# A change to a kernel

A Trainium2 kernel in Tile. Each change is traced through the code before it is run; then its result is given, and at the end why.

## The inputs

From the reference program:

~~~python
D_MODEL = 1024
BATCH = 1
SEQ = 1024
DEPTH = 1
GRID_W = 64
WIN_H_MAX = 8
WIN_W = 16
ATTN_HEADS = 8
ATTN_HEAD_DIM = 64
ATTN_WIDTH = ATTN_HEADS * ATTN_HEAD_DIM
DN_HEADS = 4
DN_HEAD_DIM = 128
DN_WIDTH = DN_HEADS * DN_HEAD_DIM
DN_CONV = 5
DN_CHUNK = 64
D_MIX = ATTN_WIDTH + DN_WIDTH
IN_COLS = 3 * ATTN_WIDTH + 4 * DN_WIDTH + 4 * DN_HEADS
N_GROUPS = 8
EXPERTS_PER_GROUP = 8
N_EXPERTS = N_GROUPS * EXPERTS_PER_GROUP
TOP_K_IN_GROUP = 2
D_EXPERT = D_MODEL // 4
MOE_BLOCK = 256
EPS = 1e-6
kernel_name = 'hybrid_na_gdn_hmoe_block'
_drawn_inputs = setup_inputs
def setup_inputs(seed: int = 0) -> dict:
    key = jax.random.key(seed)
    ks = jax.random.split(key, 24)
    f32 = jnp.float32
    nrm = lambda k, shape, s: jax.random.normal(k, shape, f32) * s
    gain = lambda k, shape: 1.0 + 0.01 * jax.random.normal(k, shape, f32)
    L = DEPTH
    dt = jnp.exp(jax.random.uniform(ks[9], (L, 2, DN_HEADS), f32, np.log(1e-3), np.log(1e-1)))
    return {
        'x': nrm(ks[0], (BATCH, SEQ, D_MODEL), 1.0),
        'ln1_g': gain(ks[1], (L, D_MODEL)),
        'w_in': nrm(ks[2], (L, D_MODEL, IN_COLS), D_MODEL ** -0.5),
        'attn_q_norm_g': gain(ks[3], (L, ATTN_HEAD_DIM)),
        'attn_k_norm_g': gain(ks[4], (L, ATTN_HEAD_DIM)),
        'attn_rpb': nrm(ks[5], (L, ATTN_HEADS, 2 * WIN_H_MAX - 1, 2 * WIN_W - 1), 0.1),
        'attn_out_norm_g': gain(ks[6], (L, ATTN_WIDTH)),
        'dn_conv_w': nrm(ks[7], (L, DN_CONV, 3 * DN_WIDTH), DN_CONV ** -0.5),
        'dn_a_log': jnp.log(jax.random.uniform(ks[8], (L, 2, DN_HEADS), f32, 1.0, 16.0)),
        'dn_dt_bias': dt + jnp.log(-jnp.expm1(-dt)),
        'dn_out_norm_g': gain(ks[10], (L, DN_HEAD_DIM)),
        'w_out': nrm(ks[11], (L, D_MIX, D_MODEL), D_MIX ** -0.5),
        'ln2_g': gain(ks[12], (L, D_MODEL)),
        'router_group_w': nrm(ks[13], (L, D_MODEL, N_GROUPS), D_MODEL ** -0.5),
        'router_group_b': nrm(ks[14], (L, N_GROUPS), 0.01),
        'router_expert_w': nrm(ks[15], (L, D_MODEL, N_EXPERTS), D_MODEL ** -0.5),
        'router_expert_b': nrm(ks[16], (L, N_EXPERTS), 0.01),
        'expert_w_gate': nrm(ks[17], (L, N_EXPERTS, D_MODEL, D_EXPERT), D_MODEL ** -0.5),
        'expert_w_up': nrm(ks[18], (L, N_EXPERTS, D_MODEL, D_EXPERT), D_MODEL ** -0.5),
        'expert_w_down': nrm(ks[19], (L, N_EXPERTS, D_EXPERT, D_MODEL), D_EXPERT ** -0.5),
    }
def setup_inputs(seed=0):
    import zlib
    import numpy as np
    out = dict(_drawn_inputs(seed))
    spreads = {}
    factors = {'ln1_g': 3.419,
     'attn_q_norm_g': 5.32,
     'attn_k_norm_g': 5.974,
     'attn_out_norm_g': 5.575,
     'dn_out_norm_g': 6.419,
     'ln2_g': 4.292,
     'router_group_b': 5.399,
     'router_expert_b': 6.69}
    for name, (base, spread) in spreads.items():
        noise = np.random.default_rng([zlib.crc32(name.encode()), seed]).standard_normal(out[name].shape)
        drawn = base * np.exp(spread * noise) if base else spread * noise
        out[name] = __import__('jax').numpy.asarray(drawn.astype(out[name].dtype))
    for name, factor in factors.items():
        out[name] = (out[name] * factor).astype(out[name].dtype)
    return out
~~~

## The kernel

This version passes the check below. Parts that the changes do not touch are left out, as marked.

~~~python
from contextlib import ExitStack
import concourse.bass as bass
import concourse.tile as tile
from concourse import mybir
from concourse.masks import make_identity
from concourse._compat import with_exitstack
F32 = mybir.dt.float32
F32R = mybir.dt.float32r
I32 = mybir.dt.int32
U32 = mybir.dt.uint32
AF = mybir.ActivationFunctionType
OP = mybir.AluOpType
BF16 = mybir.dt.bfloat16
AX = mybir.AxisListType
PSUM = bass.MemoryType.PSUM
DRAM = bass.MemoryType.DRAM
P = 128
S = 1024
D = 1024
NT = S // P
NK = D // P
AH, AD = 8, 64
DH, DD = 4, 128
CH = 64
NCH = S // CH
EPS = 1e-6
NEG = -1.0e30
CAP = 64
OOB = 65536.0
MW = 12
KC0 = (0, 8, 24, 32)
@with_exitstack
def tile_layer(ctx, tc, a, out, dbg=None):
    nc = tc.nc
    pe, act, dve, pool, sp = nc.tensor, nc.scalar, nc.vector, nc.gpsimd, nc.sync
    def dump(name, t):
        if dbg and name in dbg:
            sp.dma_start(dbg[name], t)
    cst = ctx.enter_context(tc.tile_pool(name="cst", bufs=1))
    dram = ctx.enter_context(tc.tile_pool(name="scr", bufs=1, space=DRAM))
    ident = cst.tile([P, P], F32, name="ident")
    make_identity(nc, ident)
    mhalf = cst.tile([P, 32], F32, name="mhalf")
    pool.memset(mhalf, -0.5)
    def rsqrt(dst, src):
        n = src.shape[1]
        pool.tensor_tensor(dst, src, mhalf[:, :n], op=OP.pow)
    mix = ExitStack()
    psF = mix.enter_context(tc.tile_pool(name="psF", bufs=3, space=PSUM))
    prj = ExitStack()
    hpool = prj.enter_context(tc.tile_pool(name="hpool", bufs=1))
    h_hi = hpool.tile([P, NK, S], F32R, name="h_hi")
    h_lo = hpool.tile([P, NK, S], F32R, name="h_lo")
    lng = ExitStack()
    dnp = lng.enter_context(tc.tile_pool(name="dnp", bufs=1, side="right"))
    qkT = dnp.tile([P, 2, DH, S], F32, name="qkT")
    wpl = prj.enter_context(tc.tile_pool(name="wpl", bufs=2))
    psP = ExitStack()
    psB = psP.enter_context(tc.tile_pool(name="psB", bufs=5, space=PSUM, side="right"))
    def load_split(src, cols):
        hi = wpl.tile([P, NK, 256], F32R, name="w_hi")[:, :, :cols]
        lo = wpl.tile([P, NK, 256], F32R, name="w_lo")[:, :, :cols]
        for k in range(0, NK, 2):
            raw = wpl.tile([P, 2, 256], F32, name="w_raw")[:, :, :cols]
            sp.dma_start(raw, src[:, k:k + 2])
            act.activation(hi[:, k:k + 2], raw, AF.Copy)
            dve.tensor_sub(lo[:, k:k + 2], raw, hi[:, k:k + 2].bitcast(F32))
        return hi, lo
    def mm3(dst, st, mv):
        n = len(st)
        for i in range(n):
            (sh, sl), (mh, ml) = st[i], mv[i]
            pe.matmul(dst, sh, mh, start=(i == 0), stop=False)
            pe.matmul(dst, sh, ml, start=False, stop=False)
            pe.matmul(dst, sl, mh, start=False, stop=(i == n - 1))
    e0 = ExitStack()
    xp = e0.enter_context(tc.tile_pool(name="xp", bufs=8, side="right"))
    xs = e0.enter_context(tc.tile_pool(name="xs", bufs=2, side="right"))
    ln1 = cst.tile([P, NK], F32, name="ln1")
    ss = cst.tile([P, 3, NT], F32, name="ss")
    hn = []
    for t in range(NT):
        xt = xp.tile([P, D], F32, name="xt")
        (sp if t % 2 == 0 else act).dma_start(xt, a["x"][t * P:(t + 1) * P, :])
        if t == 3:
            act.dma_start(ln1, a["ln1"])
        hn.append(xt)
    for t in range(NT):
        xt = hn[t]
        sq = xs.tile([P, D], F32, name="sq")
# ... lines 91 to 97 left out
        if t % 4 == 3:
            t0 = t - 3
            for k in range(NK):
                pt = psB.tile([P, 4, P], F32, name="pB")
# ... lines 102 to 106 left out
                dve.scalar_tensor_tensor(h_lo[:, k, t0 * P:(t0 + 4) * P], pf, ln1[:, k:k + 1], hi.bitcast(F32),
                                         op0=OP.mult, op1=OP.subtract)
    e0.close()
    onesm = cst.tile([P, P], F32, name="onesm")
    pool.memset(onesm, 1.0)
    blk = dnp.tile([P, 2, 64], F32, name="blk")
# ... lines 113 to 115 left out
    sel = dnp.tile([P, 2, P], F32, name="sel")
# ... lines 117 to 119 left out
    tri = dnp.tile([P, 2, 64], F32, name="tri")
# ... lines 121 to 125 left out
    i64 = dnp.tile([P, 64], F32, name="i64")
    dve.tensor_copy(i64[0:64, :], ident[0:64, 0:64])
    dve.tensor_copy(i64[64:128, :], ident[64:128, 64:128])
    ag = dnp.tile([P, 2, DH], F32, name="ag")
# ... lines 130 to 132 left out
    convw = dnp.tile([P, 12, 5], F32, name="convw")
    act.dma_start(convw, a["convw"])
    qkg = cst.tile([P, 2], F32, name="qkg")
# ... lines 136 to 138 left out
    cv = dnw.enter_context(tc.tile_pool(name="cv", bufs=2))
    nat = dnw.enter_context(tc.tile_pool(name="nat", bufs=2))
    dabT = cv.tile([64, S], F32, name="acc")
    whi, wlo = load_split(a["w_dab"], 64)
    for n in range(2):
        pd = psF.tile([P, 512], F32, name="pA")
# ... lines 145 to 148 left out
    gt = dnp.tile([P, 10, NCH, DH], F32, name="gt")
    X, T1, T2, BETA, G, GC, EGC, DL, C1, C2 = (gt[:, i] for i in range(10))
    egl = dnp.tile([P, 2, NCH, DH], F32, name="egl")
    nE = dnp.tile([P, NCH, DH], F32, name="nE")
    def gates():
        pg = psB.tile([P, 512], F32, name="pB")
# ... lines 155 to 181 left out
        pc = psB.tile([P, 512], F32, name="pB")
# ... lines 183 to 193 left out
    k_d = dram.tile([S, DH, DD], F32, name="k_d")
    v_d = dram.tile([S, DH, DD], F32, name="v_d")
    SA_d = dram.tile([P, NCH, DH, 2, CH], F32, name="SA_d")
    kq = cst.tile([P, 4, NT, DH], F32, name="kq")
    cq = cst.tile([P, 3, NT, DH], F32, name="cq")
    KSS, QSS, NK1, RK = (kq[:, i] for i in range(4))
    def dn_mm(m, wsp):
        whi, wlo = (v[:, :, (m % 2) * P:(m % 2) * P + P] for v in wsp)
        raw = cv.tile([P, S + 4], F32, name="raw")
        pool.memset(raw[:, 0:2], 0.0)
        pool.memset(raw[:, S + 2:S + 4], 0.0)
        for n in range(2):
            pd = psF.tile([P, 512], F32, name="pA")
            mm3(pd, [(whi[:, k, :], wlo[:, k, :]) for k in range(NK)],
                [(h_hi[:, k, n * 512:(n + 1) * 512], h_lo[:, k, n * 512:(n + 1) * 512]) for k in range(NK)])
            act.activation(raw[:, 2 + n * 512:2 + (n + 1) * 512], pd, AF.Copy)
        return raw
    def dn_conv(m, raw):
        sec, h = divmod(m, 4)
        acc = cv.tile([P, S], F32, name="acc")
        act.activation(acc, raw[:, 0:S], AF.Copy, scale=convw[:, m, 0:1])
        for t in range(1, 5):
            dve.scalar_tensor_tensor(acc, raw[:, t:t + S], convw[:, m, t:t + 1], acc, op0=OP.mult, op1=OP.add)
        dst = qkT[:, sec, h, :] if sec < 2 else acc
        act.activation(dst, acc, AF.Silu)
        return dst
    def dn_turn(m, dst):
        sec, h = divmod(m, 4)
        for t in range(0, NT, 4):
            pt = psB.tile([P, 4, P], F32, name="pB")
            for j in range(4):
                pe.transpose(pt[:, j, :], dst[:, (t + j) * P:(t + j + 1) * P], ident)
            if sec < 2:
                sq = nat.tile([P, 4, P], F32, name="sq")
                act.activation(sq, pt, AF.Square)
                dve.tensor_reduce((KSS, QSS)[sec][:, t:t + 4, h], sq, axis=AX.X, op=OP.add)
            if sec != 1:
                nt = nat.tile([P, 4, P], F32, name="nt")
# ... lines 232 to 237 left out
    dcp = dec.enter_context(tc.tile_pool(name="dcp", bufs=1, side="right"))
    dc2 = dec.enter_context(tc.tile_pool(name="dc2", bufs=2, side="right"))
    de = dcp.tile([P, NCH, DH, CH], F32, name="de")
    def decay(n):
        dg = dc2.tile([P, 8, CH], F32, name="dg")
        gcb = GC[:, n:n + 2, :].rearrange("p n h -> p (n h)")[:, :, None].to_broadcast([P, 8, CH])
        pool.tensor_tensor(dg, i64[:, None, :].to_broadcast([P, 8, CH]), gcb, op=OP.mult)
        pr = psB.tile([P, 8, CH], F32, name="pB")
# ... lines 246 to 254 left out
    def norms():
# ... lines 256 to 259 left out
        prk = psB.tile([P, 512], F32, name="pB")
# ... lines 261 to 268 left out
    def chunk_mats(n):
        dve.tensor_tensor(de[:, n:n + 2], de[:, n:n + 2], C1[:, n:n + 2, :, None].to_broadcast([P, 2, DH, CH]), op=OP.mult)
        cm = dc2.tile([P, 2, DH, 2, CH], F32, name="cm")
        for j in range(2):
            pG = psB.tile([P, DH, 2, CH], F32, name="pB")
            for hh in range(DH):
                for d in range(2):
                    c0 = step(d, n + j) * CH
                    pe.matmul(pG[d * 64:(d + 1) * 64, hh], qkT[:, 0, hh, c0:c0 + CH], qkT[:, :, hh, c0:c0 + CH],
                              start=True, stop=True)
            dve.tensor_tensor(cm[:, j], pG, de[:, n + j, :, None, :].to_broadcast([P, DH, 2, CH]), op=OP.mult)
        pool.dma_start(SA_d[:, n:n + 2], cm)
# ... lines 281 to 303 left out
    dn_turn(11, last)
    dec.close()
    dnw.close()
    npool = prj.enter_context(tc.tile_pool(name="npool", bufs=2, reuse_waits="tile"))
    z_d = dram.tile([S, DH * DD], F32, name="z_d")
    av_d = dram.tile([S, AH * AD], F32, name="av_d")
    q_d = dram.tile([2, P, 2, 2, 2, S // 2], F32, name="q_d")
    kk_d = dram.tile([2, P, 2, 2, S], F32, name="kk_d")
    border = (2, 3, 0, 1, 6, 4, 7, 5)
    def nat_mm(tp, wsp):
        pd = psF.tile([P, 2, 256], F32, name="pA")
        for j in range(2):
            tk = slice((2 * tp + j) * P, (2 * tp + j + 1) * P)
            mm3(pd[:, j], [(h_hi[:, k, tk], h_lo[:, k, tk]) for k in range(NK)],
                [(wsp[0][:, k, :], wsp[1][:, k, :]) for k in range(NK)])
        return pd
    def nat_out(b, tp, pd):
        kind, half = divmod(b, 2)
        ev = npool.tile([P, 2, 256], F32, name="ev")
        act.activation(ev, pd, AF.Copy)
        dst = (z_d, av_d)[kind][tp * 256:(tp + 1) * 256, half * 256:(half + 1) * 256]
        act.dma_start(dst.rearrange("(j p) c -> p j c", p=P), ev)
    def nat_norm(pd):
        pv = pd.rearrange("p j (h e) -> p (j h) e", e=AD)
        qn = npool.tile([P, 8, AD], F32, name="qn")
        rs = npool.tile([P, 3, 8], F32, name="rsn")
        act.activation(qn, pv, AF.Square)
        dve.tensor_reduce(rs[:, 0], qn, axis=AX.X, op=OP.add)
        dve.tensor_scalar(rs[:, 1], rs[:, 0], 1.0 / AD, EPS, op0=OP.mult, op1=OP.add)
        rsqrt(rs[:, 2], rs[:, 1])
        dve.tensor_tensor(qn, pv, rs[:, 2, :, None].to_broadcast([P, 8, AD]), op=OP.mult)
        return qn
    def nat_turn(b, tp, qn):
        kind, half = divmod(b, 2)
        pt = psF.tile([P, 2, 2, P], F32, name="pA")
        for j in range(2):
            for c in range(2):
                dst = pt[:, c, j]
                if kind == 2:
                    dst = pt[:, c].rearrange("p j t -> p (j t)").rearrange("p (w r x) -> p r w x", w=4, r=4)[:, 2 * j:2 * j + 2]
                pe.transpose(dst, qn[:, j * 4 + c * 2:j * 4 + c * 2 + 2].rearrange("p h e -> p (h e)"), ident)
        gain = qkg[:, kind - 2:kind - 1]
        pf = pt.rearrange("p c j t -> p c (j t)")
        ev = npool.tile([P, 2, 2, 256], F32, name="ev2")
        act.activation(ev[:, 0].bitcast(F32R), pf, AF.Copy, scale=gain)
        dve.scalar_tensor_tensor(ev[:, 1], pf, gain, ev[:, 0], op0=OP.mult, op1=OP.subtract)
        if kind == 3:
            pool.dma_start(kk_d[half].rearrange("p i c t -> p (i c) t")[:, :, tp * 256:(tp + 1) * 256],
                           ev.rearrange("p i c t -> p (i c) t"))
        else:
            dst = q_d[half, :, tp // 2].rearrange("p i c (w y) -> p (i c w) y", w=4)
            pool.dma_start(dst[:, :, tp % 2 * 64:tp % 2 * 64 + 64], ev.rearrange("p i c (w y) -> p (i c w) y", w=4))
    ws = {b: load_split(a["w_nat"][b], 256) for b in border[:2]}
    scn = ExitStack()
    X_d = dram.tile([2, P, 2, 32, 32], F32, name="X_d")
    T_d = dram.tile([P, NCH, DH, CH], F32, name="T_d")
    NH = NCH * DH
    Sv = SA_d.rearrange("(d b r) n h s (e c) -> s d b e (n h) r c", d=2, b=2, e=2)[0]
    inv = ExitStack()
    cbp = inv.enter_context(tc.tile_pool(name="cbp", bufs=1, side="right"))
    cb = cbp.tile([P, NH, 32], F32, name="cb")
    pool.dma_start(cb[0:32], Sv[0, 0, 1].rearrange("m r c -> r m c"))
    pool.dma_start(cb[96:128], Sv[1, 1, 0].rearrange("m r c -> r m c"))
    with tc.tile_pool(name="sy", bufs=1, side="right") as sy:
        sa = sy.tile([P, 2, 32, 32], F32, name="sa")
        sf = sy.tile([P, 2, 32, 32], F32, name="sf")
        xt = sy.tile([P, 2, 32, 32], F32, name="xt")
        tmp = sy.tile([P, 512], F32, name="tmp")
# ... lines 372 to 387 left out
    with tc.tile_pool(name="ty", bufs=1, side="right") as ty:
        TT = ty.tile([P, NH, CH], F32, name="TT")
        XdT = ty.tile([P, NH, 32], F32, name="XdT")
        wt = ty.tile([P, NH, 32], F32, name="wt")
        pool.memset(TT[32:64, :, 0:32], 0.0)
        pool.memset(TT[64:96, :, 32:64], 0.0)
        for m0, m1 in ((0, 16), (16, 64)):
            for d in range(2):
                for b in range(2):
                    p0 = d * 64 + b * 32
                    pool.dma_start(TT[p0:p0 + 32, m0:m1, b * 32:b * 32 + 32],
                                   X_d[d, d * 64 + m0:d * 64 + m1, b].rearrange("m p q -> p m q"))
                    sp.dma_start(XdT[p0:p0 + 32, m0:m1], X_d[1 - d, d * 64 + m0:d * 64 + m1, b].rearrange("m p q -> p m q"))
        for g in range(4):
            ms = range(g * 16, g * 16 + 16)
            gs = slice(g * 16, g * 16 + 16)
            pw = psB.tile([P, 16, 32], F32, name="pB")
            for m in ms:
                pe.matmul(pw[32:64, m % 16], cb[0:32, m], XdT[0:32, m], start=True, stop=True)
                pe.matmul(pw[64:96, m % 16], cb[96:128, m], XdT[96:128, m], start=True, stop=True)
            act.activation(wt[32:64, gs], pw[32:64], AF.Copy)
            dve.tensor_copy(wt[64:96, gs], pw[64:96])
            px = psB.tile([P, 16, 32], F32, name="pB")
            for m in ms:
                pe.matmul(px[0:32, m % 16], wt[32:64, m], TT[32:64, m, 32:64], start=True, stop=True)
                pe.matmul(px[96:128, m % 16], wt[64:96, m], TT[64:96, m, 0:32], start=True, stop=True)
            act.activation(TT[0:32, gs, 32:64], px[0:32], AF.Copy, scale=-1.0)
            dve.tensor_scalar(TT[96:128, gs, 0:32], px[96:128], -1.0, None, op0=OP.mult)
            pool.dma_start(T_d[:, g * 4:g * 4 + 4], TT[:, gs].rearrange("p (n h) c -> p n h c", h=DH))
    inv.close()
    psP.close()
    on_d = dram.tile([2, S, DH * DD], F32, name="on_d")
    sc1 = scn.enter_context(tc.tile_pool(name="sc1", bufs=1, side="right"))
    sc2 = scn.enter_context(tc.tile_pool(name="sc2", bufs=2, side="right"))
    psK = scn.enter_context(tc.tile_pool(name="psK", bufs=1, space=PSUM, side="right"))
    hf = [slice(d * 64, d * 64 + 64) for d in range(2)]
    atb = [sc1.tile([P, 2, DH, 2, CH], F32, name=f"at{i}") for i in range(2)]
    wb = [sc1.tile([P, DH, 2, DD], F32, name=f"w{i}") for i in range(2)]
# ... lines 426 to 429 left out
    for n in range(NCH):
        ch = [slice(step(d, n) * CH, step(d, n) * CH + CH) for d in range(2)]
        kn = sc2.tile([P, DH, DD], F32, name="kn")
        vn = sc2.tile([P, DH, DD], F32, name="vn")
        at, w = atb[n % 2], wb[n % 2]
# ... lines 435 to 440 left out
        kd = sc2.tile([P, DH, DD], F32, name="kd")
# ... lines 442 to 444 left out
        else:
            r = sc2.tile([P, DH, DD], F32, name="r")
            pk = psK.tile([P, DH, DD], F32, name="pk")
# ... lines 448 to 451 left out
        pw = psK.tile([P, DH, DD], F32, name="pw")
# ... lines 453 to 457 left out
        if n < NCH - 1:
            sn = sc2.tile([P, DH, 2, DD], F32, name="sn")
            for g in range(0, DH, 2):
                ps = psK.tile([P, 2, 2, DD], F32, name=f"ps{g}")
# ... lines 462 to 464 left out
                    dve.tensor_copy(sn[:, g:g + 2], ps)
                else:
                    pool.tensor_tensor(sn[:, g:g + 2], st[:, g:g + 2],
                                       egl[:, :, n, g:g + 2].rearrange("p d h -> p h d")[:, :, :, None].to_broadcast([P, 2, 2, DD]),
                                       op=OP.mult)
                    dve.tensor_tensor(sn[:, g:g + 2], ps, sn[:, g:g + 2], op=OP.add)
        o = sc2.tile([P, DH, DD], F32, name="o")
        if n > 0:
            po = psK.tile([P, DH, DD], F32, name="po")
            for h in range(DH):
                for d in range(2):
                    pe.matmul(po[hf[d], h], qkT[:, 1, h, ch[d]], st[:, h, d], start=True, stop=True)
                act.activation(o[:, h], po[:, h], AF.Copy, scale=EGC[:, n, h:h + 1])
        po = psK.tile([P, DH, DD], F32, name="po")
        for h in range(DH):
            for d in range(2):
                pe.matmul(po[hf[d], h], at[hf[d], 0, h, d], w[hf[d], h, d], start=True, stop=True)
        if n == 0:
            dve.tensor_copy(o, po)
        else:
            dve.tensor_tensor(o, po, o, op=OP.add)
        for d in range(2):
            pool.dma_start(on_d[d, ch[d]], o[hf[d]].rearrange("p h e -> p (h e)"))
        if n < NCH - 1:
            st = sn
    todo = []
    for bi, b in enumerate(border):
        if bi + 1 < len(border) and border[bi + 1] not in ws:
            ws[border[bi + 1]] = load_split(a["w_nat"][border[bi + 1]], 256)
        for tp in range(NT // 2):
            pd = nat_mm(tp, ws[b])
            if todo:
                nat_turn(*todo.pop())
            if b // 2 < 2:
                nat_out(b, tp, pd)
            else:
                todo.append((b, tp, nat_norm(pd)))
    nat_turn(*todo.pop())
    scn.close()
    lng.close()
    prj.close()
    atp = mix.enter_context(tc.tile_pool(name="atp", bufs=1, reuse_waits="tile"))
    e4 = ExitStack()
    a1 = e4.enter_context(tc.tile_pool(name="a1", bufs=1, side="right", reuse_waits="tile"))
    a2 = e4.enter_context(tc.tile_pool(name="a2", bufs=2, side="right", reuse_waits="tile"))
    psQ = mix.enter_context(tc.tile_pool(name="psQ", bufs=2, space=PSUM, side="right", reuse_waits="tile"))
    aTs = [p.tile([P, AH // 2, S // 2], F32, name="aT") for p in (a1, atp)]
    vw = a1.tile([P, 4, 4, AH * AD], F32, name="vw")
    for w in range(4):
        for r in range(4):
            src = av_d.rearrange("(g r c) f -> r c g f", g=4, r=4)[r, KC0[w]:KC0[w] + 32]
            sp.dma_start(vw[r * 32:(r + 1) * 32, w], src)
    blocks = [(half, pr, w, h) for half in range(2) for pr in range(AH // 2) for w in range(4) for h in range(2)]
    qks, lgs, bts, pvs, pTs = {}, {}, {}, {}, {}
    def load_qk(half, pr):
        q2 = a2.tile([P, 2, 512], F32R, name="q2")
        k2 = a2.tile([P, 2, 768], F32R, name="k2")
        kl = a2.tile([64, 2, 768], F32R, name="kl")
        heads = lambda v: v.rearrange("(h e) t -> e h t", h=2)
        ks = slice(half * 256, half * 256 + 768)
        for u in range(2):
            pool.dma_start(q2[u * 64:(u + 1) * 64], heads(q_d[pr // 2, :, half, u, pr % 2]))
            pool.dma_start(k2[u * 64:(u + 1) * 64], heads(kk_d[pr // 2, :, 0, pr % 2, ks]))
        pool.dma_start(kl, heads(kk_d[pr // 2, :, 1, pr % 2, ks]))
        qks[half, pr] = q2, k2, kl
    def attn_logits(i):
        half, pr, w, h = blocks[i]
        if w == 0 and h == 0:
            if i == 0:
                load_qk(0, 0)
            if i + 8 < len(blocks):
                load_qk(*blocks[i + 8][:2])
        if h == 0:
            bts[i // 2] = a2.tile([P, 2, 384], F32, name="bt")
            sp.dma_start(bts[i // 2], a["bias"][pr, w * 2 + half])
        q2, k2, kl = qks[half, pr]
        kv = lambda t: t.rearrange("p (r c) -> p r c", c=64)[:, :, KC0[w]:KC0[w] + 32]
        pq = psQ.tile([P, 384], F32, name="pq")
        pqv = pq.rearrange("p (r c) -> p r c", c=32)
        pe.matmul(pqv, q2[:, h, w * P:(w + 1) * P], kv(k2[:, h]), start=True, stop=False)
        pe.matmul(pqv, q2[0:64, h, w * P:(w + 1) * P], kv(kl[:, h]), start=False, stop=True)
        mx = a2.tile([P, 4], F32, name="mx", bufs=4)
        lg = lgs[i] = a2.tile([P, 384], F32, name="lg", bufs=4)
        dve.tensor_tensor_reduce(lg, pq, bts[i // 2][:, h], 1.0, NEG, op0=OP.add, op1=OP.max, accum_out=mx[:, 0:1])
        dve.tensor_scalar(mx[:, 1:2], mx[:, 0:1], -1.0, None, op0=OP.mult)
        act.activation(lg, lg, AF.Exp, bias=mx[:, 1:2], accum_out=mx[:, 2:3])
        dve.reciprocal(mx[:, 3:4], mx[:, 2:3])
        dve.tensor_scalar(lg, lg, mx[:, 3:4], None, op0=OP.mult)
    def attn_turn(i):
        lg = lgs.pop(i)
        pt = psQ.tile([P, 4, P], F32, name="pt")
        for g in range(3):
            pe.transpose(pt[:, g], lg[:, g * P:(g + 1) * P], ident)
        pTs[i] = a2.tile([P, 3, P], F32, name="pT")
        act.activation(pTs[i], pt[:, 0:3], AF.Copy)
    def attn_values(i):
        half, pr, w, h = blocks[i]
        if h == 0:
            pvs[i // 2] = psQ.tile([P, P], F32, name="pv", bufs=1)
        pv, pT, hc = pvs[i // 2], pTs.pop(i), (pr * 2 + h) * AD
        for g in range(3):
            pe.matmul(pv[h * 64:h * 64 + 64], vw[:, w, half + g, hc:hc + AD], pT[:, g], start=(g == 0), stop=(g == 2))
        if h == 1:
            av = aTs[half][:, pr].rearrange("p (r c) -> p r c", c=64)[:, :, w * 16:w * 16 + 16]
            return dve.tensor_copy(av, pv.rearrange("p (r c) -> p r c", c=16))
    rc = mix.enter_context(tc.tile_pool(name="rc", bufs=1, reuse_waits="tile"))
    o2 = mix.enter_context(tc.tile_pool(name="o2", bufs=2, reuse_waits="tile"))
    wop = mix.enter_context(tc.tile_pool(name="wop", bufs=1, reuse_waits="tile"))
    dng = rc.tile([P, 1], F32, name="dng")
    sp.dma_start(dng, a["dng"])
    aog = rc.tile([P, AH // 2], F32, name="aog")
    sp.dma_start(aog, a["aog"])
    def load_wo(half):
        hi = wop.tile([P, 4, D], F32R, name="wo_hi")
        lo = wop.tile([P, 4, D], F32R, name="wo_lo")
        for k in range(4):
            for n in range(0, D, 512):
                raw = wop.tile([P, 512], F32, name="wo_raw", bufs=2)
                sp.dma_start(raw, a["w_out"][:, half * 4 + k, n:n + 512])
                act.activation(hi[:, k, n:n + 512], raw, AF.Copy)
                dve.tensor_sub(lo[:, k, n:n + 512], raw, hi[:, k, n:n + 512].bitcast(F32))
        return hi, lo
    xd_d = dram.tile([S, D], F32, name="xd_d")
    dns = {}
    def dn_pre(t):
        tk = slice(t * P, (t + 1) * P)
        zt = o2.tile([P, DH, DD], F32, name="zt")
        sp.dma_start(zt.rearrange("p h e -> p (h e)"), z_d[tk])
        ot = o2.tile([P, DH, DD], F32, name="ot")
        ob = o2.tile([P, DH, DD], F32, name="ob")
        sp.dma_start(ot.rearrange("p h e -> p (h e)"), on_d[0, tk])
        sp.dma_start(ob.rearrange("p h e -> p (h e)"), on_d[1, tk])
        x2 = o2.tile([P, D], F32, name="x2", bufs=5)
        sp.dma_start(x2, a["x"][tk, :])
        act.activation(zt, zt, AF.Silu)
        dve.tensor_tensor(ot, ot, ob, op=OP.add)
        act.activation(ob, ot, AF.Square)
        ms = o2.tile([P, 3, DH], F32, name="ms")
        dve.tensor_reduce(ms[:, 0], ob, axis=AX.X, op=OP.add)
        dve.scalar_tensor_tensor(ms[:, 1], ms[:, 0], 1.0 / DD, cq[:, 2, t], op0=OP.mult, op1=OP.mult)
        dve.tensor_scalar(ms[:, 1], ms[:, 1], EPS, None, op0=OP.add)
        rsqrt(ms[:, 2], ms[:, 1])
        dve.tensor_tensor(ms[:, 2], ms[:, 2], cq[:, 1, t], op=OP.mult)
        for h in range(DH):
            dve.scalar_tensor_tensor(ot[:, h], ot[:, h], ms[:, 2, h:h + 1], zt[:, h], op0=OP.mult, op1=OP.mult)
        dns[t] = ot, x2
    def dn_turn2(t):
        ot, x2 = dns[t]
        pt = psF.tile([P, DH, P], F32, name="pA")
        for h in range(DH):
            pe.transpose(pt[:, h], ot[:, h], ident)
        d_hi = o2.tile([P, DH, P], F32R, name="t_hi")
        d_lo = o2.tile([P, DH, P], F32R, name="t_lo")
        act.activation(d_hi, pt, AF.Copy, scale=dng)
        dve.scalar_tensor_tensor(d_lo, pt, dng, d_hi.bitcast(F32), op0=OP.mult, op1=OP.subtract)
        dns[t] = d_hi, d_lo, x2
    def dn_mm2(t):
        d_hi, d_lo, x2 = dns.pop(t)
        for n in range(2):
            pw = psF.tile([P, 512], F32, name="pA")
            cs = slice(n * 512, (n + 1) * 512)
            mm3(pw, [(d_hi[:, k], d_lo[:, k]) for k in range(4)], [(wo[0][:, k, cs], wo[1][:, k, cs]) for k in range(4)])
            dve.tensor_tensor(x2[:, cs], pw, x2[:, cs], op=OP.add)
        pool.dma_start(xd_d[t * P:(t + 1) * P], x2)
    tbl = dram.tile([64 * S, 4], I32, name="tbl")
    tblv = tbl.rearrange("(b p r) w -> b p r w", p=P, r=32)
    ln2 = rc.tile([P, 2, NK], F32, name="ln2")
    wr = rc.tile([P, NK, 72], F32, name="wr")
    br = rc.tile([P, 72], F32, name="br")
    iot = rc.tile([P, 64], F32, name="iot")
    tokc = rc.tile([P, NT], F32, name="tokc")
    before = rc.tile([P, P], BF16, name="before")
    onesb = rc.tile([P, P], BF16, name="onesb")
    oh = rc.tile([P, NT, 64], BF16, name="oh")
    x2_d = dram.tile([S, D], F32, name="x2_d")
    fa = rc.tile([P, 2, NT], F32, name="fa")
    def router_consts():
        pad = rc.tile([P, 32, 4], I32, name="pad")
# ... lines 643 to 653 left out
        pool.affine_select(before, onesb, pattern=[[1, P]], compare_op=OP.is_gt, fill=0.0, base=0, channel_multiplier=-1)
    aos, rts, placed = {}, {}, []
    def ao_pre(t):
        aT = aTs[t // 4][:, :, t % 4 * P:t % 4 * P + P]
        x2 = o2.tile([P, D], F32, name="x2", bufs=5)
        sp.dma_start(x2, xd_d[t * P:(t + 1) * P])
        sq = o2.tile([P, AH // 2, P], F32, name="zt")
        act.activation(sq, aT, AF.Square)
        a_hi = o2.tile([P, AH // 2, P], F32R, name="t_hi")
        a_lo = o2.tile([P, AH // 2, P], F32R, name="t_lo")
        dve.tensor_tensor(aT, aT, aog[:, :, None].to_broadcast([P, AH // 2, P]), op=OP.mult)
        act.activation(a_hi, aT, AF.Copy)
        dve.tensor_sub(a_lo, aT, a_hi.bitcast(F32))
        aos[t] = x2, sq, a_hi, a_lo
    def ao_mm(t):
        x2, sq, a_hi, a_lo = aos[t]
        tk = slice(t * P, (t + 1) * P)
        psa = psQ.tile([P, 384], F32, name="pq")
        for pr in range(AH // 2):
            pe.matmul(psa[:, 0:1], sq[:, pr], onesm[:, 0:1], start=(pr == 0), stop=(pr == 3))
        dve.tensor_scalar(fa[:, 0, t:t + 1], psa[:, 0:1], 1.0 / (AH * AD), EPS, op0=OP.mult, op1=OP.add)
        rsqrt(fa[:, 1, t:t + 1], fa[:, 0, t:t + 1])
        for n in range(2):
            pw = psF.tile([P, 512], F32, name="pA")
# ... lines 678 to 683 left out
    def router_turn(t):
        x2 = aos.pop(t)[0]
        rt = o2.tile([P, 64], F32, name="rt")
        xT = o2.tile([P, NK, P], F32, name="xTr")
        act.activation(xT.rearrange("p k t -> p (k t)"), x2, AF.Square, accum_out=rt[:, 0:1])
        dve.tensor_scalar(rt[:, 1:2], rt[:, 0:1], 1.0 / D, EPS, op0=OP.mult, op1=OP.add)
        rsqrt(rt[:, 2:3], rt[:, 1:2])
        for g in range(2):
            pt = psQ.tile([P, 4, P], F32, name="pt")
            for k in range(4):
                pe.transpose(pt[:, k], x2[:, (g * 4 + k) * P:(g * 4 + k + 1) * P], ident)
            if g == 0:
                act.activation(xT[:, g * 4:g * 4 + 4], pt, AF.Copy)
            else:
                dve.tensor_copy(xT[:, g * 4:g * 4 + 4], pt)
        rts[t] = rt, xT
    def router_pick(t):
        rt, xT = rts[t]
        pl = psQ.tile([P, 384], F32, name="pq")
        for k in range(NK):
            pe.matmul(pl[:, :72], xT[:, k], wr[:, k], start=(k == 0), stop=(k == NK - 1))
        lg = o2.tile([P, 72], F32, name="rlg")
        dve.scalar_tensor_tensor(lg, pl[:, :72], rt[:, 2:3], br, op0=OP.mult, op1=OP.add)
        mi = o2.tile([P, 2, 8], U32, name="mi")
        mf = o2.tile([P, 2, 8], F32, name="mf")
# ... lines 709 to 715 left out
        ig = o2.tile([P, 8, 8], F32, name="ig")
# ... lines 717 to 721 left out
        gk = o2.tile([P, 3, 2], F32, name="gk")
        GATE, EID, RNK = (gk[:, i] for i in range(3))
        dve.scalar_tensor_tensor(EID, gs.to_broadcast([P, 2]), 8.0, mf[:, 1, 0:2], op0=OP.mult, op1=OP.add)
        o64 = o2.tile([P, 2, 64], F32, name="o64")
# ... lines 726 to 729 left out
        dve.scalar_tensor_tensor(rt[:, 6:7], rt[:, 5:6], 1.0, rt[:, 4:5], op0=OP.add, op1=OP.mult)
        dve.reciprocal(GATE[:, 0:1], rt[:, 6:7])
        dve.tensor_tensor(GATE[:, 1:2], GATE[:, 0:1], rt[:, 5:6], op=OP.mult)
        row = o2.tile([P, 2, 4], I32, name="row", bufs=NT)
        rf = row.bitcast(F32)
        dve.tensor_copy(row[:, :, 0:2], tokc[:, t:t + 1, None].to_broadcast([P, 2, 2]))
        dve.tensor_copy(rf[:, :, 2], GATE)
        dve.tensor_copy(rf[:, :, 3], rt[:, 2:3].to_broadcast([P, 2]))
        rts[t] = o64, EID, RNK, row
    def router_rank(t):
        o64, EID, RNK, row = rts.pop(t)
        pn = psQ.tile([P, P], F32, name="pv", bufs=1)
        for u in range(t):
            pe.matmul(pn[:, :64], onesb, oh[:, u], start=(u == 0), stop=False)
        pe.matmul(pn[:, :64], before, oh[:, t], start=(t == 0), stop=True)
        for c in range(2):
            dve.scalar_tensor_tensor(o64[:, c], o64[:, c], 1.0, pn[:, :64], op0=OP.mult, op1=OP.mult, accum_out=RNK[:, c:c + 1])
        slot = o2.tile([P, 2], I32, name="slot", bufs=NT)
        dve.scalar_tensor_tensor(slot, EID, float(S), RNK, op0=OP.mult, op1=OP.add)
        for c in range(2):
            ins = pool.indirect_dma_start(out=tbl, out_offset=bass.IndirectOffsetOnAxis(ap=slot[:, c:c + 1], axis=0),
                                          in_=row[:, c], in_offset=None)
            for i in placed:
                tc.declare_no_dep(ins.ins, i.ins, reason="every token and expert has its own slot")
            placed.append(ins)
    stages = ((ao_pre, 1), (ao_mm, 0), (router_turn, -1), (router_pick, -2), (router_rank, -3))
    tail = [(f, i + o) for i in range(-1, NT + 3) for f, o in stages if 0 <= i + o < NT]
    wo = load_wo(1)
    dn_pre(0)
    nb = len(blocks)
    for i in range(nb + 3):
        if i < nb:
            attn_logits(i)
        if 0 <= i - 2 < nb:
            attn_turn(i - 2)
        if 0 <= i - 3 < nb:
            last = attn_values(i - 3)
        t, q = divmod(i - 1, 4)
        if q == 0 and 0 <= t < NT - 1:
            dn_pre(t + 1)
        if q == 1 and 0 <= t < NT:
            dn_turn2(t)
        if q == 3 and 0 <= t < NT:
            dn_mm2(t)
        if i == 33:
            router_consts()
            wo = load_wo(0)
        if i > 38 and i % 2 == 0 and not (tail[0][0] is ao_pre and tail[0][1] == 4):
            f, t = tail.pop(0)
            f(t)
    e4.close()
    mwA = ctx.enter_context(tc.tile_pool(name="mwA", bufs=4, side="right", reuse_waits="tile"))
    def load_w(mw, e, eng=sp, after=None, how=mybir.DependencyClass.Sync, w=None, parts=(0, 1, 2)):
        if w is None:
            w = mw.tile([P, 3, 2048], F32, name="we")
        for i in parts:
            ins = eng.dma_start(w[:, i], a[("w_gate", "w_up", "w_down")[i]][e].rearrange("(p k) f -> p (k f)", p=P))
            if after is not None:
                tc.add_manual_dep(ins.ins, after.ins.name, mybir.DependencyInfo(how, mybir.DependencyReason.DATA),
                                  reason="more urgent transfers first")
        return w
    steps = [(gp, gp * 8 + j) for j in range(8) for gp in range(4)]
    wt = {}
    pace = [steps[i // 2][1] + 32 * (i % 2) for i in range(4)]
    for f, t in [(None, 0)] + tail:
        ins = f(t) if f else last
        if f is None or f is ao_mm and 4 <= t < 7:
            e = pace.pop(0)
            wt.setdefault(e % 32, []).append(load_w(mwA, e, after=ins))
    cnt = rc.tile([1, 64], F32, name="cnt")
    lim = rc.tile([1, 14], F32, name="lim")
    over = o2.tile([P, D], F32, name="x2", bufs=5)[0:1, :64 * 14].rearrange("p (e i) -> p e i", i=14)
    ci = cst.tile([1, 128], I32, name="ci")
    pn = psQ.tile([P, P], F32, name="pv", bufs=1)
    for u in range(NT):
        pe.matmul(pn[0:1, :64], onesb[:, 0:1], oh[:, u], start=(u == 0), stop=(u == NT - 1))
    dve.tensor_copy(cnt, pn[0:1, :64])
    dve.tensor_tensor(ci[:, 0:32], cnt[:, 0:32], cnt[:, 32:64], op=OP.max)
    pool.iota(lim, pattern=[[CAP, 14]], base=2 * CAP, channel_multiplier=0, allow_small_or_imprecise_dtypes=True)
    dve.tensor_tensor(over, cnt[:, :, None].to_broadcast([1, 64, 14]), lim[:, None, :].to_broadcast([1, 64, 14]), op=OP.is_gt)
    dve.tensor_reduce(cnt, over, axis=AX.X, op=OP.add)
    dve.tensor_copy(ci[:, 64:128], cnt)
    dve.tensor_reduce(lim[:, 0:1], cnt, axis=AX.X, op=OP.add)
    dve.tensor_copy(ci[:, 32:33], lim[:, 0:1])
    mix.close()
    m1 = ctx.enter_context(tc.tile_pool(name="m1", bufs=1, reuse_waits="tile"))
    m2 = ctx.enter_context(tc.tile_pool(name="m2", bufs=2, reuse_waits="tile"))
    mwB = ctx.enter_context(tc.tile_pool(name="mwB", bufs=2, reuse_waits="tile"))
    psX = ctx.enter_context(tc.tile_pool(name="psX", bufs=2, space=PSUM, reuse_waits="tile"))
    ln2p = m1.tile([P, NK], F32, name="ln2p")
    act.dma_start(ln2p, a["ln2"][:, 1])
    tS = [m1.tile([P, 32, 4], I32, name=f"tS{i}") for i in range(2)]
    tv = tbl.rearrange("(d e r) w -> d r e w", d=2, r=S)
    for tl in range(2):
        for d in range(2):
            (act, sp)[d].dma_start(tS[tl][d * 64:(d + 1) * 64], tv[d, tl * CAP:(tl + 1) * CAP])
    LA = 3
    xgb = [m1.tile([P, D], F32, name=f"xg{i}") for i in range(LA + 1)]
    xg2 = [m1.tile([P, D], F32, name=f"xh{i}") for i in range(2)]
    for x in xgb + xg2:
        dve.memset(x, 0.0)
    rows = {gp: [] for gp in range(4)}
    def gather(xg, meta, n):
        return pool.indirect_dma_start(out=xg[:n], out_offset=None, in_=x2_d, in_offset=bass.IndirectOffsetOnAxis(ap=meta[:n, 0:1], axis=0),
                                bounds_check=S - 1, oob_is_err=False)
    def turn(xg, n):
        xT = m2.tile([P, NK, P], F32, name="xT", bufs=3)
        for g in range(2):
            pt = psX.tile([P, 4, P], F32, name="pt")
            for k in range(4):
                pe.transpose(pt[:, k, :n], xg[:n, g * 4 + k:D:NK], ident[:n, :n])
            dve.tensor_tensor(xT[:, g * 4:g * 4 + 4, :n], pt[:, :, :n],
                              ln2p[:, g * 4:g * 4 + 4, None].to_broadcast([P, 4, n]), op=OP.mult)
        return xT
    def experts(ws, meta, xT, gp, between=None):
        n = CAP * len(ws)
        mf = meta.bitcast(F32)
        pp = psX.tile([P, 2, 256], F32, name="pp")
        order = [(k, d) for k in range(NK) for d in range(len(ws))]
        if between is None:
            order.sort(key=lambda kd: kd[1])
        for k, d in order:
            pe.matmul(pp[d * CAP:(d + 1) * CAP], xT[:, k, d * CAP:(d + 1) * CAP],
                      ws[d][:, 0:2, k * 256:(k + 1) * 256], start=(k == 0), stop=(k == NK - 1))
        if between:
            between()
        sg = m2.tile([P, 256], F32, name="sg")
        act.activation(sg[:n], pp[:n, 0], AF.Silu, scale=mf[:n, 3:4])
        dve.scalar_tensor_tensor(sg[:n], pp[:n, 1], mf[:n, 3:4], sg[:n], op0=OP.mult, op1=OP.mult)
        ph = psX.tile([P, 2, P], F32, name="ph", bufs=1)
        for k in range(2):
            pe.transpose(ph[:, k, :n], sg[:n, k:256:2], ident[:n, :n])
        hT = m2.tile([P, 2, P], F32, name="hT")
        act.activation(hT[:, :, :n], ph[:, :, :n], AF.Copy)
        yg = m2.tile([P, D], F32, name="yg", bufs=3)
        for c in range(2):
            cs = slice(c * 512, (c + 1) * 512)
            po = psX.tile([P, 512], F32, name="po")
            for k in range(2):
                for d, w in enumerate(ws):
                    pe.matmul(po[d * CAP:(d + 1) * CAP], hT[:, k, d * CAP:(d + 1) * CAP],
                              w[:, 2, k * D + c * 512:k * D + (c + 1) * 512], start=(k == 0), stop=(k == 1))
            dve.tensor_scalar(yg[:n, cs], po[:n], mf[:n, 2:3], None, op0=OP.mult)
        ins = pool.indirect_dma_start(out=out, out_offset=bass.IndirectOffsetOnAxis(ap=meta[:n, 0:1], axis=0), in_=yg[:n],
                                      in_offset=None, bounds_check=S - 1, oob_is_err=False, compute_op=OP.add)
        if gp is None:
            return
        for g, ii in rows.items():
            if g != gp:
                for i in ii:
                    tc.declare_no_dep(ins.ins, i.ins, reason="rows of the tokens of other groups")
        rows[gp].append(ins)
    NS = len(steps)
    more, xTs = {}, {}
    def second(i):
        e = steps[i][1]
        more[i] = nc.values_load(ci[:, e:e + 1], min_val=0, max_val=S)
        with tc.If(more[i] > CAP):
            gather(xg2[i % 2], tS[1][:, e], P)
    for i in range(LA):
        ins = gather(xgb[i], tS[0][:, steps[i][1]], P)
    xTs[0] = turn(xgb[0], P)
    second(0)
    for i in range(NS):
        gp, e = steps[i]
        if i + 2 < NS:
            f = steps[i + 2][1]
            mw = mwB if i % 3 == 0 else mwA
            args = (pool, ins, mybir.DependencyClass.NoSync) if i == 0 else ()
            if i + 2 < NS - 1:
                wt[f] = (load_w(mw, f, *args), load_w(mw, f + 32, *args))
            else:
                wt[f] = [load_w(mw, f + 32 * d, parts=(0, 1)) for d in range(2)]
                for d in range(2):
                    load_w(mw, f + 32 * d, w=wt[f][d], parts=(2,))
        if i + LA < NS:
            gather(xgb[(i + LA) % (LA + 1)], tS[0][:, steps[i + LA][1]], P)
        def ahead():
            if i + 1 < NS:
                xTs[i + 1] = turn(xgb[(i + 1) % (LA + 1)], P)
        experts(wt[e], tS[0][:, e], xTs[i], gp, ahead if i + 1 < NS else None)
        if i + 1 < NS:
            second(i + 1)
        with tc.If(more[i] > CAP):
            experts(wt[e], tS[1][:, e], turn(xg2[i % 2], P), gp, list)
    rest = nc.values_load(ci[:, 32:33], min_val=0, max_val=S)
    with tc.If(rest > 0):
        with tc.For_i(0, 64) as e:
            left = nc.values_load(ci[:, bass.ds(e + 64, 1)], min_val=0, max_val=14)
            with tc.For_i(0, left) as i:
                w = load_w(mwA, e)
                meta = m2.tile([P, 4], I32, name="meta")
                sp.dma_start(meta[:CAP], tbl[bass.ds(e * S + i * CAP + 2 * CAP, CAP)])
                gather(xg2[0], meta, CAP)
                experts([w], meta, turn(xg2[0], CAP), None)
def layout(inputs):
    import numpy as np
    g = {k: np.asarray(v) for k, v in inputs.items()}
    a = {}
    col = lambda v, n: np.ascontiguousarray(v.reshape(n, P).T)
    a["x"] = g["x"][0]
    a["ln1"] = col(g["ln1_g"][0], NK)
    w = g["w_in"][0]
    wk = lambda cols: w[:, cols].reshape(NK, P, -1).transpose(1, 0, 2)
    dq = 3 * AH * AD
    order = [dq + s * 512 + h * P for s in (1, 0, 2) for h in range(4)]
    a["w_dn"] = np.stack([np.concatenate([wk(slice(c, c + P)) for c in order[i:i + 2]], 2) for i in range(0, 12, 2)])
    cw = g["dn_conv_w"][0]
    a["convw"] = np.ascontiguousarray(np.stack([cw[:, c - dq:c - dq + P].T for c in order], 1))
    dab0 = 3584
    wd = np.zeros((P, NK, 64), np.float32)
    for d in range(2):
        for ab in range(2):
            wd[:, :, d * 32 + ab * 4:d * 32 + ab * 4 + 4] = wk(slice(dab0 + ab * 8 + d * 4, dab0 + ab * 8 + d * 4 + 4))
    a["w_dab"] = wd
    a["w_nat"] = np.stack([wk(slice(c, c + 256)) for c in (3072, 3328, 1024, 1280, 0, 256, 512, 768)])
    a["qkg"] = np.stack([np.tile(g[k][0], 2) for k in ("attn_q_norm_g", "attn_k_norm_g")], 1)
    a["aog"] = col(g["attn_out_norm_g"][0], 4)
    a["dng"] = g["dn_out_norm_g"][0][:, None]
    l2 = g["ln2_g"][0]
    a["ln2"] = np.stack([col(l2, NK), l2.reshape(P, NK)], 1)
    a["w_r"] = np.concatenate([g["router_group_w"][0], g["router_expert_w"][0]], 1).reshape(NK, P, 72).transpose(1, 0, 2)
    a["b_r"] = np.concatenate([g["router_group_b"][0], g["router_expert_b"][0]])[None]
    a["w_gate"], a["w_up"], a["w_down"] = (g[f"expert_w_{n}"][0] for n in ("gate", "up", "down"))
    a["w_out"] = g["w_out"][0].reshape(NK, P, D).transpose(1, 0, 2)
    rpb = g["attn_rpb"][0]
    bias = np.full((AH // 2, 8, P, 2, 384), NEG, np.float32)
    qr, qc = np.divmod(np.arange(P), 16)
    kr, kc = np.divmod(np.arange(384), 32)
    for w in range(4):
        for half in range(2):
            r, c = (half * 8 + qr)[:, None], (w * 16 + qc)[:, None]
            rr, cc = (half * 4 + kr)[None], (KC0[w] + kc)[None]
            r0, c0 = np.clip(r - 4, 0, 8), np.clip(c - 8, 0, 48)
            ok = (rr >= r0) & (rr < r0 + 8) & (cc >= c0) & (cc < c0 + 16)
            qi, ki = np.nonzero(ok)
            for h in range(AH):
                bias[h // 2, w * 2 + half, qi, h % 2, ki] = rpb[h, (rr - r + 7)[qi, ki], (cc - c + 15)[qi, ki]]
    a["bias"] = bias
    a["a_log"], a["dt_bias"] = g["dn_a_log"][0], g["dn_dt_bias"][0]
    return {k: np.ascontiguousarray(v) for k, v in a.items()}
def kernel(**inputs):
    import concourse.bacc as bacc
    from concourse.bass_utils import run_bass_kernel_spmd
    arrays = layout(inputs)
    nc = bacc.Bacc("TRN2", target_bir_lowering=False, num_devices=1)
    args = {k: nc.dram_tensor(f"in_{k}", v.shape, mybir.dt.from_np(v.dtype), kind="ExternalInput").ap()
            for k, v in arrays.items()}
    out = nc.dram_tensor("out", (S, D), F32, kind="ExternalOutput").ap()
    with tile.TileContext(nc) as tc:
        tile_layer(tc, args, out)
    r = run_bass_kernel_spmd(nc, [{f"in_{k}": v for k, v in arrays.items()}], core_ids=[0])
    return r.results[0]["out"].reshape(1, S, D)
~~~

## The check

Each version is built for the chip and then run in the instruction-level simulator with its race detector on. The run must end, and the outputs must be finite and agree with the reference within bounds. A version can fail by a data race, a semaphore race, a deadlock, NaN or inf, wrong values, a read of memory that it has not written, or a refusal by the build. The simulator fills memory that was never written with NaN and refuses most reads of bytes that still belong to an earlier tile. Tile gives a tile its slot at its first write; tiles of one tag take their slots in the order in which the code first writes them, while other ready work may be reordered; a deadlock over slots is found when the kernel is built.

## Change 1, to the kernel above

~~~diff
--- before.py
+++ after.py
@@ -493,22 +493,19 @@
             ws[border[bi + 1]] = load_split(a["w_nat"][border[bi + 1]], 256)
         for tp in range(NT // 2):
             pd = nat_mm(tp, ws[b])
-            if todo:
-                nat_turn(*todo.pop())
             if b // 2 < 2:
                 nat_out(b, tp, pd)
             else:
                 todo.append((b, tp, nat_norm(pd)))
-    nat_turn(*todo.pop())
+            if len(todo) > 1:
+                nat_turn(*todo.pop(0))
     scn.close()
     lng.close()
-    prj.close()
-    atp = mix.enter_context(tc.tile_pool(name="atp", bufs=1, reuse_waits="tile"))
     e4 = ExitStack()
     a1 = e4.enter_context(tc.tile_pool(name="a1", bufs=1, side="right", reuse_waits="tile"))
     a2 = e4.enter_context(tc.tile_pool(name="a2", bufs=2, side="right", reuse_waits="tile"))
     psQ = mix.enter_context(tc.tile_pool(name="psQ", bufs=2, space=PSUM, side="right", reuse_waits="tile"))
-    aTs = [p.tile([P, AH // 2, S // 2], F32, name="aT") for p in (a1, atp)]
+    aTs = [a1.tile([P, AH // 2, S // 2], F32, name="aT")]
     vw = a1.tile([P, 4, 4, AH * AD], F32, name="vw")
     for w in range(4):
         for r in range(4):
@@ -567,6 +564,12 @@
         if h == 1:
             av = aTs[half][:, pr].rearrange("p (r c) -> p r c", c=64)[:, :, w * 16:w * 16 + 16]
             return dve.tensor_copy(av, pv.rearrange("p (r c) -> p r c", c=16))
+    for i in range(3):
+        attn_logits(i)
+    nat_turn(*todo.pop())
+    prj.close()
+    atp = mix.enter_context(tc.tile_pool(name="atp", bufs=1, reuse_waits="tile"))
+    aTs.append(atp.tile([P, AH // 2, S // 2], F32, name="aT"))
     rc = mix.enter_context(tc.tile_pool(name="rc", bufs=1, reuse_waits="tile"))
     o2 = mix.enter_context(tc.tile_pool(name="o2", bufs=2, reuse_waits="tile"))
     wop = mix.enter_context(tc.tile_pool(name="wop", bufs=1, reuse_waits="tile"))
@@ -758,7 +761,7 @@
     dn_pre(0)
     nb = len(blocks)
     for i in range(nb + 3):
-        if i < nb:
+        if 3 <= i < nb:
             attn_logits(i)
         if 0 <= i - 2 < nb:
             attn_turn(i - 2)
@@ -823,17 +826,17 @@
     for tl in range(2):
         for d in range(2):
             (act, sp)[d].dma_start(tS[tl][d * 64:(d + 1) * 64], tv[d, tl * CAP:(tl + 1) * CAP])
-    LA = 3
+    LA = 2
     xgb = [m1.tile([P, D], F32, name=f"xg{i}") for i in range(LA + 1)]
-    xg2 = [m1.tile([P, D], F32, name=f"xh{i}") for i in range(2)]
-    for x in xgb + xg2:
+    xg2 = m1.tile([P, D], F32, name="xg2")
+    for x in xgb + [xg2]:
         dve.memset(x, 0.0)
     rows = {gp: [] for gp in range(4)}
     def gather(xg, meta, n):
         return pool.indirect_dma_start(out=xg[:n], out_offset=None, in_=x2_d, in_offset=bass.IndirectOffsetOnAxis(ap=meta[:n, 0:1], axis=0),
                                 bounds_check=S - 1, oob_is_err=False)
     def turn(xg, n):
-        xT = m2.tile([P, NK, P], F32, name="xT", bufs=3)
+        xT = m2.tile([P, NK, P], F32, name="xT")
         for g in range(2):
             pt = psX.tile([P, 4, P], F32, name="pt")
             for k in range(4):
@@ -861,7 +864,7 @@
             pe.transpose(ph[:, k, :n], sg[:n, k:256:2], ident[:n, :n])
         hT = m2.tile([P, 2, P], F32, name="hT")
         act.activation(hT[:, :, :n], ph[:, :, :n], AF.Copy)
-        yg = m2.tile([P, D], F32, name="yg", bufs=3)
+        yg = m2.tile([P, D], F32, name="yg")
         for c in range(2):
             cs = slice(c * 512, (c + 1) * 512)
             po = psX.tile([P, 512], F32, name="po")
@@ -885,7 +888,7 @@
         e = steps[i][1]
         more[i] = nc.values_load(ci[:, e:e + 1], min_val=0, max_val=S)
         with tc.If(more[i] > CAP):
-            gather(xg2[i % 2], tS[1][:, e], P)
+            gather(xg2, tS[1][:, e], P)
     for i in range(LA):
         ins = gather(xgb[i], tS[0][:, steps[i][1]], P)
     xTs[0] = turn(xgb[0], P)
@@ -908,10 +911,10 @@
             if i + 1 < NS:
                 xTs[i + 1] = turn(xgb[(i + 1) % (LA + 1)], P)
         experts(wt[e], tS[0][:, e], xTs[i], gp, ahead if i + 1 < NS else None)
+        with tc.If(more[i] > CAP):
+            experts(wt[e], tS[1][:, e], turn(xg2, P), gp, list)
         if i + 1 < NS:
             second(i + 1)
-        with tc.If(more[i] > CAP):
-            experts(wt[e], tS[1][:, e], turn(xg2[i % 2], P), gp, list)
     rest = nc.values_load(ci[:, 32:33], min_val=0, max_val=S)
     with tc.If(rest > 0):
         with tc.For_i(0, 64) as e:
@@ -920,8 +923,8 @@
                 w = load_w(mwA, e)
                 meta = m2.tile([P, 4], I32, name="meta")
                 sp.dma_start(meta[:CAP], tbl[bass.ds(e * S + i * CAP + 2 * CAP, CAP)])
-                gather(xg2[0], meta, CAP)
-                experts([w], meta, turn(xg2[0], CAP), None)
+                gather(xg2, meta, CAP)
+                experts([w], meta, turn(xg2, CAP), None)
 def layout(inputs):
     import numpy as np
     g = {k: np.asarray(v) for k, v in inputs.items()}
~~~

### Trace

1. Hunks in order.
- H1: the projection loop appends first and calls `nat_turn(*todo.pop(0))` only when `len(todo) > 1`; the trailing `nat_turn` is removed. Touches tags `qn`, `ev2` (npool, bufs=2), `pA` (psF), DRAM `q_d`, `kk_d`.
- H2: `prj.close()` and pool `atp` move down; `a1`, `a2`, `psQ` open while `prj` is alive; `aTs` starts with one tile.
- H3: `attn_logits(0..2)` run early, then the last `nat_turn`, `prj.close()`, `atp`, the second `aT`.
- H4: the main loop skips `attn_logits` for i < 3.
- H5: `LA = 2`, one `xg2` tile, tag `xT` at the m2 default of 2 slots.
- H6: tag `yg` at 2 slots.
- H7 to H9: `xg2` without an index; the second `experts` under `tc.If` now precedes `second(i + 1)`.

2. H1 by hand. `border = (2, 3, 0, 1, 6, 4, 7, 5)`. Blocks 2, 3, 0, 1 have `b // 2 < 2` and go to `nat_out`. At (6,0) todo has one item and nothing is turned. At (6,1) it has two, and (6,0) is turned. The pattern continues through (4,·), (7,·), (5,·). At (5,3), (5,2) is turned and (5,3) remains.
Are two `qn` slots enough? `nat_norm` of (6,2) needs the slot of (6,0), whose `nat_turn` was traced one trip earlier. Two live tiles fit two slots. In `pA`, `pd` is released by `nat_norm`, so `pt` finds one of 3 slots. No cycle.

3. What does the delayed `nat_turn(5, 3)` write? `divmod(5, 2)` gives kind 2, half 1. The lines are `dst = q_d[half, :, tp // 2]` and `dst[:, :, tp % 2 * 64:tp % 2 * 64 + 64]`. That is `q_d[1, :, 1]`, columns 64 to 127 of each of the four w groups. All of `kk_d` (blocks 6 and 7) is written by then, and so are `q_d[0]` (block 4) and `q_d[1, :, 0]` (tp 0, 1 of block 5).

4. What do the early logits read? `blocks[0] = (0,0,0,0)`, `blocks[1] = (0,0,0,1)`, `blocks[2] = (0,0,1,0)`. At i = 0, `load_qk(0, 0)` and `load_qk(*blocks[8][:2])` = `load_qk(0, 1)` are traced. They read `q_d[pr // 2, :, half, u, pr % 2]` = `q_d[0, :, 0, ...]` and `kk_d[0, ..., 0:768]`. Both come from blocks 4 and 6, traced earlier, so Tile draws read-after-write edges. At i = 1 and 2 the condition `w == 0 and h == 0` is false. `q_d[1, :, 1]` is first read for half 1, pr 2, which is block 48, loaded at i = 40, long after the moved `nat_turn`. The suspicion of a read before the write closes on the index `pr // 2 = 0`.

5. Slots held by the early logits. Tag `lg` has bufs=4: lg0 to lg2 are written early, lg3 at i = 3. lg4 at i = 4 needs lg0, released by `attn_turn(0)` at i = 2. Tag `mx` is released inside `attn_logits`. Tag `bt` has 2 slots: `bts[0]` at i = 0, `bts[1]` at i = 2, `bts[2]` at i = 4 after logits 0 and 1 have read `bts[0]`. `q2`, `k2`, `kl` hold two sets; the third load stays at i = 8. `pq` is freed by `tensor_tensor_reduce`. `attn_turn(0)` pops `lgs[0]`, which exists. `aTs[1]` is appended before the first `attn_values` call.

6. PSUM. psF has 3 banks. psK (tags pk, pw, ps0, ps2, po, 5 banks) closes with `scn.close()`. psQ takes pq 2, pt 2, pv 1, giving 5. The total is 8, unchanged, since `prj` holds only SBUF pools once `psP` is closed.

7. SBUF while `prj`, `a1` and `a2` coexist, bytes per partition.
- hpool: 2 × 8 × 1024 × 4 = 65536.
- wpl: w_hi and w_lo 8192 × 2 slots each = 32768, w_raw 2 × 2048 = 4096; total 36864.
- npool × 2 slots: ev 2048, qn 2048, rsn about 128, ev2 4096; total 16640.
- cst: ident 512, onesm 512, kq 512, cq 384, ci 512, small tiles; about 3000.
- a1: aT 4 × 512 × 4 = 8192, vw 16 × 512 × 4 = 32768; total 40960.
- a2: q2 2 × 4096, k2 2 × 6144, kl 2 × 6144, bt 2 × 3072, lg 4 × 1536, pT 2 × 1536, mx small; about 48400.
The sum is 65536 + 36864 + 16640 + 3000 + 40960 + 48400 = 211400. The Trainium skill, SBUF — State Buffer, gives about 208 KiB usable after the descriptor scratch, which is 212992. The margin is about 1.5 KiB. Recount of cst with modest padding: ident 512, mhalf 128, ln1 32, ss 96, onesm 512, qkg 32, kq 512, cq 384, ci 512 = 2720; any tile in omitted lines cannot be counted. The printed tiles fit, narrowly. Pools close in stack order: `prj` is on the left with nothing above it, `a1` and `a2` on the right, psQ in PSUM. `atp`, `rc`, `o2`, `wop` open after `prj.close()`, as before.

8. H5, gather ring. `xgb` has 3 tiles. Before the loop xgb0 and xgb1 are gathered and xgb0 is turned. At i = 0 the gather goes to xgb2 and `ahead` turns xgb1. At i = 1 the gather goes to xgb0, whose reads by `turn` are traced earlier. At i = 2 the gather goes to xgb1 and `ahead` turns xgb0, holding step 3. At i = 29 step 31 lands in xgb1; at i = 30 `ahead` turns `xgb[31 % 3]` = xgb1. Indices agree. `ins` for the NoSync edge is now the second gather, still defined.

9. Tag `xT` with 2 slots. Write order: xTs[0], xTs[1] (inside `experts(0)` via `between`), xT in If(0), xTs[2], and so on. In `experts`, all matmuls reading `xT` are traced before `between()`. So when the If(0) tile is written, xTs[0] has no later readers and xTs[1] is the only live tile. Which slot does it get? Allocation is from the free pool, so it takes the slot of xTs[0]. Then xTs[2] needs a slot while xTs[1] is still read by the `pp` matmuls just ahead; the If tile was released within its block. Under strict rotation xTs[2] would want xTs[1]'s slot, released by matmuls earlier on the PE queue, and the If(1) tile would want the slot of If(0)'s tile; neither waits on later work. At most two tiles are live at any point.

10. Tag `yg` with 2 slots: each is released by its own scatter, which depends on nothing later. Only overlap is lost.

11. Single `xg2`. Order: `second(0)` gathers, If(0) turns it, `second(1)` gathers again. The reorder in H8 places the read before the overwrite, and the memset covers rows skipped as out of bounds. Both If blocks test the same `more[i]`. The tail loop gathers `xg2[:64]` before `turn(xg2, CAP)`. `more[i]` is loaded in `second(i)` before its use at trip i.

12. Partly omitted functions (ao_mm, decay, dn_turn, gates, norms, router_consts, router_pick) are not touched by the diff and are not guessed at.

13. Weighing. No certain fault appears. The riskiest new access is the early `load_qk` before the last `nat_turn`; it closes on `q_d[pr // 2, :, half, ...]` reading `q_d[0]` while the late write goes to `q_d[1, :, 1]`. The remaining risk is the SBUF sum of step 7, about 1.5 KiB under the limit, which would show as a build refusal. A slot deadlock on `xT` is a lesser possibility. The forecast is a pass.

Verdict before the run: it passes the check (chance of passing: 66 in 100).

### Result

The version deadlocked.

~~~text
DeadlockException: Deadlock detected!
Tile we_8627 (needed by I-8628, InstDMACopy from kernel.py::789) is waiting for a slot of tag 'we' (without tag= or offset=, a tile's tag is its name) of pool 'mwA' (bufs=4); all of that tag's slots are held by we_7661, we_7825, we_7944, we_8064.
Tile xg2_8447 (needed by I-8451, InstMemset from kernel.py::833) is waiting for a slot of tag 'xg2' (without tag= or offset=, a tile's tag is its name) of pool 'm1' (bufs=1); all of that tag's slots are held by xg2_8446.
Tile we_8903 (needed by I-8904, InstDMACopy from kernel.py::789) is waiting for a slot of tag 'we' (without tag= or offset=, a tile's tag is its name) of pool 'mwB' (bufs=2); all of that tag's slots are held by we_8489, we_8493.
If the tiles on a line above must be live at the same time, raise bufs= for their tag or give some of them another tag.
  line 982, in kernel: with tile.TileContext(nc) as tc:
~~~

## Trying a fix

The second line of the message names `xg2_8447`, waiting at a memset in pool `m1` (bufs=1) for the slot held by `xg2_8446`. With `LA = 2`, the names `f"xg{i}"` are xg0, xg1 and xg2. The new `xg2 = m1.tile([P, D], F32, name="xg2")` therefore shares a tag and its one slot with `xgb[2]`. `xgb[2]` is used for steps 2, 5 and so on to 29, and its last `turn` is traced at i = 28. Before that, `second(0)` and the `tc.If` of trip 0 already need the other tile. The `mwA` and `mwB` lines follow: step 0's weights are also read in that If block, so their slots stay held. Both buffers must live together, so the single buffer needs its own tag. Renaming it keeps both rings as the change meant. No other printed `m1` name collides.

~~~diff
--- before.py
+++ after.py
@@ -829,5 +829,5 @@
     LA = 2
     xgb = [m1.tile([P, D], F32, name=f"xg{i}") for i in range(LA + 1)]
-    xg2 = m1.tile([P, D], F32, name="xg2")
+    xg2 = m1.tile([P, D], F32, name="xh")
     for x in xgb + [xg2]:
         dve.memset(x, 0.0)
~~~

With tag `xh`, both memsets have a slot at once, and the If blocks no longer wait for the last use of `xgb[2]`, so the `we` tiles can be released in step order. The rename costs 4096 bytes per partition, yet `m1` still holds four such buffers against six originally. What remains is two-slot `xT` across If blocks, which the first fault may have hidden. A pass is likely. Chance of passing: 84 in 100.

The patched version passed the check.

The pass confirms that the shared tag was the fault and that `xT` and `yg` at two slots build. The rename cures it and gives up no part of the change; it was not run on a chip. One reading needs correcting: "step 0's weights are also read in that If block, so their slots stay held" fits only two of the four `mwA` slots. The other two hold step 1's weights, read at trip 1, and the `mwB` slots hold step 2's weights, loaded at i = 0 and read at trip 2, behind the same stall.

## Why change 1 failed

The rule that decides the case comes from the message itself: without `tag=` or `offset=`, a tile's tag is its name, so two such `tile()` calls that give equal names in one pool draw on the same `bufs` slots, whichever Python variables hold the tiles.

Before the change, the gather ring already had a tile named xg2. The names `f"xh{i}"` of the second-round tiles kept them on tags of their own.

On a chip. The build stops while the instructions are being ordered, so no program exists and nothing reaches a chip.

The trace in hindsight. No step compared the new tile's name with the other names in `m1`. Step 1 recorded "`LA = 2`, one `xg2` tile" without its tag or pool. Step 8 used xgb0 to xgb2 as labels and did not expand `f"xg{i}"`. Step 11, "Single `xg2`", checked the order of gather and turn, relied on the very memset that stalls, and assumed the tile had its own slot. Step 13's "No certain fault appears" is therefore false.

The two risks ranked in step 13 are not faults: the patched version keeps the same overlap of `prj`, `a1` and `a2`, and `xT` at 2 slots, and passes.

To carry over. When a change adds or renames a tile without `tag=` or `offset=`, expand every formatted name in the same pool and look for a match. Tiles of one name share that tag's `bufs` slots, and with `bufs=1` two of them that must be live together deadlock the build.
